# A change to a kernel

A Trainium2 kernel in raw Bass. Each change is traced through the code before it is run; then its result is given, and at the end why.

## The inputs

From the reference program:

~~~python
D_MODEL = 1024
BATCH = 1
SEQ = 256
DEPTH = 2
N_A = DEPTH // 2
N_B = DEPTH - N_A
CHUNK = 64
LEFT_CHUNKS = 8
BAND = (LEFT_CHUNKS + 1) * CHUNK
PAD = LEFT_CHUNKS * CHUNK
D_RNN = D_MODEL
LRU_BLOCKS = 8
LRU_BW = D_RNN // LRU_BLOCKS
CONV_W = 4
LRU_C = 8.0
N_HEADS = 16
HEAD_DIM = D_MODEL // N_HEADS
MAX_REL = 2 * CHUNK
MIN_REL = -(CHUNK - 1)
NREL = MAX_REL - MIN_REL + 1
D_FF = 4 * D_MODEL
EPS = 1e-6
DEPTH_2 = 1
MOBA_HEADS = 8
MOBA_HEAD_DIM = 64
MOBA_BLOCK = 256
MOBA_TOPK = 3
MOBA_QCHUNK = 64
SWA_Q_HEADS = 8
SWA_KV_HEADS = 2
SWA_HEAD_DIM = 64
SWA_WINDOW = 128
SWA_BLOCK = 128
MEM_HEADS = 4
MEM_HEAD_DIM = 128
MEM_LEN = 256
NUM_BUCKETS = 32
MAX_EXACT = NUM_BUCKETS // 2
REL_MAX_DISTANCE = 128
N_SELF_HEADS = MOBA_HEADS + SWA_Q_HEADS
FFN_HIDDEN = 2816
CONV_WIDTH = 3
RMS_EPS = 1e-6
MOBA_W = MOBA_HEADS * MOBA_HEAD_DIM
SWA_QW = SWA_Q_HEADS * SWA_HEAD_DIM
SWA_KVW = SWA_KV_HEADS * SWA_HEAD_DIM
MEM_W = MEM_HEADS * MEM_HEAD_DIM
_drawn_inputs = setup_inputs
def setup_inputs(seed=0):
    out = dict(first_inputs(seed))
    for name, value in second_inputs(seed + 1).items():
        if name != "x":
            out[name + "_2"] = value
    return out
def setup_inputs(seed=0):
    import zlib
    import numpy as np
    out = dict(_drawn_inputs(seed))
    spreads = {}
    factors = {'a_b_gate': 8.0,
     'kv_norm': 3.765,
     'k_norm': 8.0,
     'b_norm': 8.0,
     'b_q_norm': 8.0,
     'b_rel_bias': 6.947,
     'norm_ffn_post_2': 7.733,
     'norm_mem_2': 8.0,
     'swa_sinks_2': 33.808,
     'ffn_conv_b_2': 4.705,
     'norm_mix_post_2': 4.293,
     'rel_bias_2': 8.0,
     'w_branch_moba_2': 3.237,
     'w_branch_swa_2': 3.695}
    for name, (base, spread) in spreads.items():
        noise = np.random.default_rng([zlib.crc32(name.encode()), seed]).standard_normal(out[name].shape)
        drawn = base * np.exp(spread * noise) if base else spread * noise
        out[name] = __import__('jax').numpy.asarray(drawn.astype(out[name].dtype))
    for name, factor in factors.items():
        out[name] = (out[name] * factor).astype(out[name].dtype)
    return out
~~~

## The kernel

This version passes the check below. Parts that the changes do not touch are left out, as marked.

~~~python
from contextlib import ExitStack
import numpy as np
import concourse.bass as bass
from concourse import mybir
F32 = mybir.dt.float32
F32R = mybir.dt.float32r
ALU = mybir.AluOpType
ACT = mybir.ActivationFunctionType
AX_X = mybir.AxisListType.X
P = 128
T = 256
TT = T // P
D = 1024
KT = D // P
EPS = 1e-6
# ... lines 16 to 21 left out
SLOTS = 4
LEAD = 3
UNIT = 2048
U_REC, U_GATE, U_LRU = [0, 1, 2, 3], [4, 6, 7, 8], 5
# ... lines 26 to 33 left out
U_TWO = U_SWQ + (U_BR[1], U_BR[1] + 1)
# ... lines 35 to 39 left out
G_REC, G_GATE, G_MEMK = [0, 2, 4, 6], [8, 10, 12, 14], 16
# ... lines 41 to 45 left out
def steps_of_units():
    n = []
    for u in range(N_UNITS):
# ... lines 49 to 59 left out
        elif u >= U_FFN:
            v = u - U_FFN
            n.append(2 if v < 2 or (v < N_UNITS - U_FFN - 1 and (v - 2) % 3 < 2) else 1)
        else:
            n.append(1)
# ... lines 65 to 67 left out
def LANDED(u):
    return 16 * (u // SLOTS + 1) + 16 * sum(v <= u and v % SLOTS == u % SLOTS for v in U_TWO)
def BEFORE(u):
    return sum(STEPS[:u])
B_MEMV, B_VMB, B_VSW = range(3)
KQ_K0, KQ_Q0, KQ_Q1, KQ_K1 = range(4)
# ... lines 74 to 81 stand in the diff
XT_OF = [n + sum(d < n for d in DEFERRED) for n in range(7)]
DS_MLP0, DS_KQV, DS_MLP1, DS_FFN, DS_MIX = 0, 2, 4, 6, 8
def bank_of(g):
    if g in (G_MLP0, G_MLP0 + 1, G_MLP1, G_MLP1 + 1, G_QMB, G_QMB + 1):
        return 4 + 2 * (g % 2)
    if g in [f + i for f in (G_REC[0], G_FFN) for i in range(2)]:
        return 4 + g % 2
    for b in G_BR:
        if b <= g < b + 8:
            return (1, 0, 2, 3)[(g - b) % 4]
    return g % 2 if G_G2[0] <= g < G_FFN else g % 4
# ... lines 93 to 96 left out
R_ANORM, R_KV, R_B, R_MLP, R_MIX, R_FFN, R_MEM, R_CB, R_CW, R_LAM, R_BG = 0, 8, 16, 24, 40, 48, 56, 64, 72, 104, 112
NT = FFN * 2 // P
def bass_blocks(nc, A, out):
# ... lines 100 to 149 left out
    with ctx:
        def sb(name, shape, dt=F32):
            return ctx.enter_context(nc.sbuf_tensor(name, shape, dt))
        def sem(name):
            return ctx.enter_context(nc.semaphore(name))
        bias_rows = nc.dram_tensor("bias_rows", [32, 384], F32, kind="Internal").ap()
        raw = sb("raw", [P, SLOTS, UNIT])
        whi = sb("whi", [P, SLOTS, UNIT], F32R)
        wlo = sb("wlo", [P, SLOTS, UNIT], F32R)
        res = sb("res", [P, TT, D])
        XA = sb("XA", [P, KT, 2, T], F32R)
# ... lines 161 to 164 left out
        ident = sb("ident", [P, P])
        vecs = sb("vecs", [P, P])
# ... lines 167 to 174 left out
        ss = sb("ss", [P, 64])
        rstd = sb("rstd", [P, 32])
        mhalf = sb("mhalf", [P, 32])
        smax = sb("smax", [P, 4, 2])
        snmax = sb("snmax", [P, 4, 2])
# ... lines 180 to 188 left out
        PS = ctx.enter_context(nc.psum_tensor("PS", [P, 8, 512], F32))
        def area(o, n):
            return arena[:, o:o + n]
        S = [2048 * i for i in range(5)]
        XRO = 5 * 2048
        AO = XRO + 2072
        xn = area(S[0], 2048).rearrange("p (t n) -> p t n", t=TT)
# ... lines 196 to 200 left out
        av = area(AO, 2048).rearrange("p (k n) -> p k n", k=8)
# ... lines 202 to 224 left out
        junk = area(S[4], 2048).rearrange("p (t n) -> p t n", t=TT)
        rows_in = area(S[1], 512).rearrange("p (k n) -> p k n", k=4)
# ... lines 227 to 229 left out
        s_landed = [sem(f"landed{i}") for i in range(SLOTS)]
        s_hi = sem("split_hi")
        s_lo = sem("split_lo")
        s_step = sem("pe_steps")
# ... lines 234 to 237 left out
        s_ss, s_rstd = sem("sumsq"), sem("rstd_ready")
        s_ms, s_rms = sem("meansq_kq"), sem("rootmeansq_kq")
        s_xn, s_xnT = sem("xn_ready"), sem("xn_transposed")
        s_xhi, s_xlo = sem("x_hi"), sem("x_lo")
        s_chain = sem("dve_chain")
        s_achain = sem("act_chain")
        s_pchain = sem("pool_chain")
        s_const = sem("constants")
        s_ident = sem("identity")
        s_small, s_tables = sem("small_loads"), sem("bias_table_loads")
# ... lines 248 to 253 stand in the diff
        s_ew = sem("bias_rows_written")
        s_b1l, s_b1 = sem("bias1_loaded"), sem("bias1_masked")
        s_b2l, s_b2 = sem("bias2_loaded"), sem("bias2_masked")
        s_sp0, s_sp1, s_spz, s_cc = sem("softplus_in"), sem("softplus_in2"), sem("softplus_exp"), sem("decay_scale")
        s_convd, s_ch, s_cl = sem("conv_done"), sem("conv_hi"), sem("conv_lo")
        s_lru = sem("lru_gates")
# ... lines 260 to 281 left out
        W8 = lambda w, s: w[:, s, :].rearrange("p (k n) -> p k n", k=KT)
        W2 = lambda w, s: w[:, s, :].rearrange("p (k n) -> p k n", k=2)
        W4 = lambda w, s: w[:, s, :].rearrange("p (k n) -> p k n", k=4)
        def swq(w, s, j):
            v = w[:, s, :]
            return (v.rearrange("p (k j h n) -> p k j h n", k=KT, j=2, h=2)[:, :, j],
                    v.rearrange("p (k h j n) -> p k h j n", k=KT, h=2, j=2)[:, :, :, j])
        def mlp_base(layer):
            return (U_MLP0, G_MLP0, 0) if layer == 0 else (U_MLP1, G_MLP1, 16)
        def out_of(H):
            return H // 2 if H < 32 else 16 + (H - 32)
        def ends_out(H):
# ... lines 294 to 301 stand in the diff
            return PS[:, b:b + 2, P * (k % 4):P * (k % 4) + P]
        def resT(k):
            b, c = 2 * (k // 4) + k % 2, T * (k // 2 % 2)
            return PS[:, b, c:c + T]
        def place_of(H):
            if H < 32:
# ... lines 308 to 320 left out
        KV_BANKS = {U_K: (4, 6), U_V: (5, 7), U_K1: (5, 7), U_V1: (4, 6)}
        Q_BANKS = ((4, 0), (6, 1))
        KQT_BANKS = {KQ_K0: (2, 3), KQ_Q0: (2, 3), KQ_Q1: (5, 7), KQ_K1: (5, 7)}
        def pieces(bank0=4):
            return [(t, c, bank0 + 2 * t + c) for t in range(TT) for c in range(2)]
# ... lines 326 to 356 stand in the diff
                sp.dma_start(res[:, t, :], A["x"][0][P * t:P * t + P, :]).then_inc(s_x[t], 16)
            def load(u, slot, value):
                if value is not None:
                    sp.wait_ge(s_lo, value)
                dst = raw[:, slot, :].rearrange("p (k n) -> p k n", k=4 if u in U_TWO[2:] else w_units[u].shape[1])
                if u == 0:
                    for h in range(2):
                        sp.dma_start(dst[:, 4 * h:4 * h + 4, :], w_units[u][:, 4 * h:4 * h + 4, :])\
                          .then_inc(s_landed[slot] if h else s_w0, 16)
                    return
                if u in U_TWO[2:]:
                    for e in range(2):
                        sp.dma_start(dst[64 * e:64 * e + 64], w_units[u][e]).then_inc(s_landed[slot], 16)
                    return
                if u in U_SWQ:
                    for h in range(2):
                        sp.dma_start(dst[:, :, P * h:P * h + P], w_units[u][:, :, h, :]).then_inc(s_landed[slot], 16)
                    return
                sp.dma_start(dst, w_units[u]).then_inc(s_landed[slot], 16)
# ... lines 376 to 383 stand in the diff
            for i, (t, c, _) in enumerate(pieces()):
                sp.wait_ge(s_add, 4 * A_FFN + i + 1)
                at = slice(512 * c, 512 * c + 512)
                sp.dma_start(out[0, P * t:P * t + P, at], res[:, t, at]).then_inc(s_out, 16)
            sp.wait_ge(s_out, 16 * 4)
        @block.gpsimd
        def _(pool):
            pool.memset(ident[:], 0.0).then_inc(s_ident, 1)
            pool.wait_ge(s_ident, 1)
            pool.affine_select(out=ident[:], in_=ident[:], compare_op=ALU.not_equal, fill=1.0, base=0,
# ... lines 394 to 399 stand in the diff
                chain[0] += 1
                ins.then_inc(s_pchain, 1)
                pool.wait_ge(s_pchain, chain[0])
            def roots(b):
                for t in range(TT):
                    pool.wait_ge(s_ss, SUMS[b] + 2 * t + 2)
                    link(pool.tensor_scalar(ss[:, 4 + t:5 + t], ss[:, 2 * t:2 * t + 1], ss[:, 2 * t + 1:2 * t + 2], EPS,
# ... lines 407 to 413 stand in the diff
                    pool.tensor_tensor(dsc[:, col + t:col + t + 1], ss[:, 4 + t:5 + t], power[:, 0:1], ALU.pow)\
                        .then_inc(s_rstd, 1)
# ... lines 416 to 422 stand in the diff
                pool.dma_start(dst, src).then_inc(s_tables, 16)
            pool.wait_ge(s_sp1, 1)
            link(pool.tensor_tensor(sp_a[:], sp_b[:], sp_b[:], ALU.mult))
            TERMS = 9
            link(pool.tensor_scalar(cneg[:], sp_a[:], 2.0 / (2 * TERMS + 1), 2.0 / (2 * TERMS - 1), ALU.mult, ALU.add))
            for n in range(TERMS - 2, -1, -1):
                link(pool.tensor_tensor(cneg[:], cneg[:], sp_a[:], ALU.mult))
                link(pool.tensor_scalar(cneg[:], cneg[:], 1.0, 2.0 / (2 * n + 1), ALU.mult, ALU.add))
            link(pool.tensor_tensor(cneg[:], cneg[:], sp_b[:], ALU.mult))
            link(pool.tensor_tensor(cneg[:], cneg[:], sp_c[:], ALU.add))
            link(pool.tensor_scalar(cpos[:], cneg[:], LRU_C, 0.0, ALU.mult, ALU.add))
            pool.tensor_scalar(cneg[:], cneg[:], -LRU_C, 0.0, ALU.mult, ALU.add).then_inc(s_cc, 1)
# ... lines 435 to 449 left out
            for r in range(4):
                pool.wait_ge(s_ms, r + 1)
                link(pool.tensor_scalar(kss[:, r % 2, :], kss[:, r % 2, :], EPS, 0.0, ALU.add, ALU.add))
                pool.tensor_tensor(krs[:, r % 2, :], kss[:, r % 2, :], mhalf[:, 0:16], ALU.pow).then_inc(s_rms, 1)
# ... lines 454 to 462 left out
            for b in (1, 2):
# ... lines 464 to 467 left out
                for k in range(8):
                    g = G_BR[b] + k
                    pool.wait_ge(s_evac, g + 1)
                    pool.tensor_tensor(merged[:, k, :], merged[:, k, :], ubr[:, g % 4, :], ALU.add).then_inc(s_sum, 1)
# ... lines 472 to 476 left out
            pool.tensor_tensor(dsc[:, DS_FFN:DS_FFN + 2], ss[:, 12:14], mhalf[:, 0:2], ALU.pow).then_inc(s_rstd, 2)
            roots(SQ_POST[1])
        @block.scalar
        def _(act):
            chain = [0]
            def link(ins):
                chain[0] += 1
                ins.then_inc(s_achain, 1)
                act.wait_ge(s_achain, chain[0])
            def split(u, it=0, units=0, steps=0, part=None):
                if u is None or u >= N_UNITS:
                    return
                s = u % SLOTS
                act.wait_ge(s_landed[s], it * (16 * units // SLOTS) + LANDED(u))
                if u >= SLOTS:
                    act.wait_ge(s_step, it * steps + AFTER[u - SLOTS])
                if u in U_SWQ:
                    act.activation(swq(whi, s, 0)[0], swq(raw, s, 0)[1], ACT.Copy)
                    act.activation(swq(whi, s, 1)[0], swq(raw, s, 1)[1], ACT.Copy).then_inc(s_hi, 1)
                    return
                if part is not None:
                    c = UNIT // 2 * part
                    ins = act.activation(whi[:, s, c:c + UNIT // 2], raw[:, s, c:c + UNIT // 2], ACT.Copy)
                    if part == 1:
                        ins.then_inc(s_hi, 1)
                    elif u in HALVED:
                        ins.then_inc(s_whh, 1)
                    return
                act.activation(whi[:, s, :], raw[:, s, :], ACT.Copy).then_inc(s_hi, 1)
            def evac(g, step, dst, func=ACT.Copy, scale=1.0):
                act.wait_ge(s_step, step)
                act.activation(dst, PS[:, bank_of(g), 0:T], func, scale=scale).then_inc(s_evac, 1)
            def unit_a(u, g, dsts, func=ACT.Copy, scale=1.0):
                split(u + LEAD)
                for m, dst in enumerate(dsts):
                    evac(g + m, BEFORE(u) + m + 1, dst, func, scale)
            def unit_b(u):
                split(u + LEAD)
            def squares(b, src, ready):
                for i, (t, c, bank) in enumerate(pieces()):
# ... lines 517 to 523 stand in the diff
                return lambda i: act.wait_ge(s_add, 4 * product + i + 1)
            def norm(n, src, outs, ready, bank=0):
                squares(SQ_NORM[n], src, ready)
                norm_hi(n, outs, bank)
            def lift_hi(n, outs, u_last):
                i = 0
                for o, (X, row) in enumerate(outs):
                    if o == 1:
                        act.wait_ge(s_step, AFTER[u_last])
                    for k in range(KT):
                        if o == 0 and k % 4 == 0:
                            act.wait_ge(s_xnT, XT_OF[n] + k // 4 + 1)
                        if i >= 2:
                            act.wait_ge(s_xlo, NORM_HI[n] + i - 1)
                        act.activation(X[:, k, 0, :], resT(k), ACT.Copy,
                                       scale=vecs[:, row + k:row + k + 1]).then_inc(s_xhi, 1)
                        i += 1
            def squares_res(b):
                for t, c, _ in pieces_c():
                    at = slice(512 * c, 512 * c + 512)
                    act.activation(xn[:, t, at], res[:, t, at], ACT.Square, scale=D ** -0.5,
                                   accum_out=ss[:, 2 * t + c:2 * t + c + 1]).then_inc(s_ss, 1)
            def norm_hi(n, outs, bank=0):
                act.wait_ge(s_xnT, XT_OF[n] + 1)
                i = 0
                for X, row in outs:
                    for k in KO:
                        if i >= 2:
                            act.wait_ge(s_xlo, NORM_HI[n] + i - 1)
# ... lines 553 to 567 stand in the diff
                if k >= 2:
# ... lines 569 to 578 stand in the diff
            def rec_unit(i):
                u, g = U_REC[i], G_REC[i]
                split(u + LEAD)
                for m, k in enumerate((2 * i, 2 * i + 1)):
                    act.wait_ge(s_step, BEFORE(u) + m + 1)
                    v = PS[:, bank_of(g + m), 0:T]
                    act.activation(xrec[:, k, 3:3 + T], v, ACT.Copy)
                    act.activation(xc[:, k, :], v, ACT.Identity, scale=vecs[:, R_CW + 24 + k:R_CW + 25 + k],
                                   bias=vecs[:, R_CB + k:R_CB + k + 1]).then_inc(s_evac, 1)
            def conv_hi(i):
                for k in (2 * i, 2 * i + 1):
                    act.wait_ge(s_convd, k + 1)
                    act.activation(XB[:, k, 0, :], xc[:, k, :], ACT.Copy).then_inc(s_ch, 1)
# ... lines 592 to 594 left out
            def decay(h):
                act.wait_ge(s_lru, 8)
                act.wait_ge(s_cc, 1)
                for n in range(4 * h, 4 * h + 4):
                    act.activation(av[:, n, :], rg[:, n, :], ACT.Exp, scale=cneg[:, n:n + 1]).then_inc(s_a, 1)
                for n in range(4 * h, 4 * h + 4):
                    act.activation(rg[:, n, :], rg[:, n, :], ACT.Tanh, scale=cpos[:, n:n + 1]).then_inc(s_a, 1)
# ... lines 602 to 608 left out
            squares(SQ_NORM[1], xn, lambda i: act.wait_ge(s_mem, 16))
# ... lines 610 to 613 left out
            for n in range(8):
                act.wait_ge(s_step, BEFORE(U_LRU) + n + 1)
# ... lines 616 to 684 left out
            def kq_evac(r):
                act.wait_ge(s_kqT, r + 1)
                isq = r in (KQ_Q0, KQ_Q1)
                dst, k0 = (qT if isq else kT), 4 * (r >= KQ_Q1)
# ... lines 689 to 691 left out
            def values_out(u, c):
                act.wait_ge(s_step, AFTER[u + 1])
                act.activation(vtok[:, 0, 512 * c:512 * c + 512], PS[:, KV_BANKS[u][0], :], ACT.Copy,
                               scale=dsc[:, DS_KQV:DS_KQV + 1]).then_inc(s_vev, 1)
# ... lines 696 to 708 left out
            def exps(H):
                pr, _, r = place_of(H)
                act.wait_ge(s_max, H + 1)
                if H < 32:
                    act.activation(pr[:, 0:P], pr[:, 0:P], ACT.Exp, bias=snmax[:, r, 0:1],
                                   accum_out=ssum[:, r, 0:1])
                    ins = act.activation(pr[:, P:3 * P], pr[:, P:3 * P], ACT.Exp, bias=snmax[:, r, 1:2],
                                         accum_out=ssum[:, r, 1:2])
# ... lines 717 to 821 left out
            def squares_post(t, ready):
                for i, (_, c, bank) in list(enumerate(pieces()))[2 * t:2 * t + 2]:
                    ready(i)
                    act.activation(junk[:, t, 512 * c:512 * c + 512], PS[:, bank, :], ACT.Square, scale=D ** -0.5,
                                   accum_out=ss[:, i:i + 1]).then_inc(s_ss, 1)
            def squares_ffn(t):
                for i, (_, c, _) in list(enumerate(pieces()))[2 * t:2 * t + 2]:
                    act.wait_ge(s_add, 4 * A_OUT2 + i + 1)
                    at = slice(512 * c, 512 * c + 512)
                    act.activation(junk[:, t, at], res[:, t, at], ACT.Square, scale=D ** -0.5,
                                   accum_out=ss[:, 8 + i:9 + i]).then_inc(s_ssf, 1)
# ... lines 833 to 863 left out
        def _(pe):
            def group(g, slot, m, view, ktiles, X, it=0, groups=0, k0=0, xready=None):
                if g >= ring_of(g):
                    pe.wait_ge(s_evac, it * groups + g - ring_of(g) + 1)
                hi, lo = view(whi, slot), view(wlo, slot)
                for i, k in enumerate(KO if ktiles == KT else range(ktiles)):
                    if xready is not None:
                        pe.wait_ge(s_xlo, xready + i + 1)
                    for w, part in ((hi, 0), (hi, 1), (lo, 0)):
                        ins = pe.matmul(PS[:, bank_of(g), 0:T], w[:, k, P * m:P * m + P], X[:, k0 + k, part, :],
                                        start=(i == 0 and part == 0 and w is hi), stop=(i == ktiles - 1 and w is lo),
                                        skip_group_check=True)
# ... lines 876 to 888 left out
            def first_up(u, g, n, second_half):
# ... lines 890 to 892 left out
                hi, lo = W8(whi, u % SLOTS), W8(wlo, u % SLOTS)
                for k in range(KT):
                    if k == 2:
                        second_half()
                    pe.wait_ge(s_xlo, NORM_HI[n] + k + 1)
                    for m in range(2):
                        for w, part in ((hi, 0), (hi, 1), (lo, 0)):
                            ins = pe.matmul(PS[:, bank_of(g + m), 0:T], w[:, k, P * m:P * m + P], XA[:, k, part, :],
                                            start=(k == 0 and part == 0 and w is hi), stop=(k == KT - 1 and w is lo),
                                            skip_group_check=True)
                        if k == KT - 1:
                            ins.then_inc(s_step, 1)
            def tokens(slot, view, ktiles, X, k0, bank, n, first, last, c0=0, width=512, pieces_=False, lift=None):
                hi, lo = view(whi, slot), view(wlo, slot)
                def add(t, c, k, part, w, opens, closes):
                    return pe.matmul(PS[:, bank + n * t + c, 0:width], X[:, k0 + k, part, P * t:P * t + P],
                                     w[:, k, c0 + 512 * c:c0 + 512 * c + width], start=opens, stop=closes,
                                     skip_group_check=True)
                if last and pieces_:
# ... lines 912 to 919 left out
                    ins.then_inc(s_step, 1)
# ... lines 921 to 927 left out
                ins.then_inc(s_step, 1)
            def layer_b(u, X, bank=4, pieces_=True, ready=None, lift=None):
                for i in range(4):
                    have(u + i)
                    if ready is not None:
                        ready(i)
                    tokens((u + i) % SLOTS, W2, 2, X, 2 * i, bank, 2, i == 0, i == 3, pieces_=pieces_,
                           lift=lift)
            def norm_T(n, bank=0):
                for t in range(TT):
                    pe.wait_ge(s_xn, XN_OF[n] + t + 1)
                    for k in range(KT):
                        ins = pe.transpose(PS[:, bank + t + 2 * (k // 4), P * (k % 4):P * (k % 4) + P],
                                           xn[:, t, P * k:P * k + P], ident[:])
                ins.then_inc(s_xnT, 1)
            def keep_warm(n):
                for _ in range(n):
# ... lines 945 to 978 stand in the diff
            s = U_LRU % SLOTS
            for n in range(8):
                pe.wait_ge(s_cl, n + 1)
                if n >= 4:
                    pe.wait_ge(s_lru, n - 3)
                for e in range(2):
                    w, wl = W8(whi, s)[:, n, P * e:P * e + P], W8(wlo, s)[:, n, P * e:P * e + P]
                    dst = PS[:, 4 + n % 4, T * e:T * e + T]
                    pe.matmul(dst, w, XB[:, n, 0, :], start=(e == 0), stop=False, skip_group_check=True)
                    pe.matmul(dst, w, XB[:, n, 1, :], start=False, stop=False, skip_group_check=True)
                    ins = pe.matmul(dst, wl, XB[:, n, 0, :], start=False, stop=(e == 1), skip_group_check=True)
                ins.then_inc(s_step, 1)
# ... lines 991 to 1002 left out
            layer_b(U_ROUT, XA, ready=lambda i: pe.wait_ge(s_yl, i // 2 + 1), lift=A_ROUT)
# ... lines 1004 to 1031 left out
            def half_columns(u, i, X, k):
                t_banks = KV_BANKS[u]
                hi, lo = W4(whi, (u + i) % SLOTS), W4(wlo, (u + i) % SLOTS)
# ... lines 1035 to 1066 left out
            for i in range(4):
                have(U_Q + i)
                hi, lo = W2(whi, (U_Q + i) % SLOTS), W2(wlo, (U_Q + i) % SLOTS)
# ... lines 1070 to 1088 left out
            def score_pair(p):
# ... lines 1090 to 1092 left out
                for last in range(2):
                    for H in (A, B):
                        at, bank, n = 64 * (H % 2), score_bank(H), H // 2 if H < 16 else H // 2 % 4
                        q = (qT if H < 16 else qT_mb if H < 24 else qT_sw)[at:at + 64, n, :]
                        k = kT_sw[at:at + 64, :] if H >= 24 else (kT if H < 16 else kT_mb)[at:at + 64, n, :]
                        if not last:
                            pe.matmul(PS[:, bank, 0:P], q[:, 0:P], k[:, 0:P], start=True, stop=False,
                                      skip_group_check=True)
                        else:
                            pe.matmul(PS[:, bank, P:3 * P], q[:, P:T], k[:, :], start=False, stop=True,
                                      skip_group_check=True).then_inc(s_S, 1)
            def pv_pair(p):
# ... lines 1105 to 1108 left out
                for last in range(2):
                    for H in (A, B):
                        lo, pT = 64 * (H % 2), place_of(H)[1]
# ... lines 1112 to 1129 left out
            CAUSAL = [0, P, 2 * P]
            FULL = [0, 2 * P, P, 3 * P]
# ... lines 1132 to 1282 left out
            def out2_piece(i, t, c):
                s = (U_OUT2 + i) % SLOTS
                hi, lo = W2(whi, s), W2(wlo, s)
# ... lines 1286 to 1343 left out
        def _(dve):
            chain = [0]
            def link(ins):
                chain[0] += 1
                ins.then_inc(s_chain, 1)
                dve.wait_ge(s_chain, chain[0])
            def split(u, it=0, units=0, part=None):
                if u is None or u >= N_UNITS:
                    return
                s = u % SLOTS
                if part == 0:
                    dve.wait_ge(s_whh, HALVED.index(u) + 1)
                else:
                    dve.wait_ge(s_hi, it * units + u + 1)
                if part is not None:
                    c = slice(UNIT // 2 * part, UNIT // 2 * part + UNIT // 2)
                    ins = dve.tensor_tensor(wlo[:, s, c], raw[:, s, c], whi[:, s, c].bitcast(F32), ALU.subtract)
                    if part == 1:
                        ins.then_inc(s_lo, 1)
                    return
                if u in U_SWQ:
                    for j in range(2):
                        ins = dve.tensor_tensor(swq(wlo, s, j)[0], swq(raw, s, j)[1], swq(whi, s, j)[0].bitcast(F32),
                                                ALU.subtract)
                    ins.then_inc(s_lo, 1)
                    return
                dve.tensor_tensor(wlo[:, s, :], raw[:, s, :], whi[:, s, :].bitcast(F32), ALU.subtract).then_inc(s_lo, 1)
            def norm(n, src, outs, late=None, bank=0):
                for t in range(TT):
                    dve.wait_ge(s_rstd, ROOTS[SQ_NORM[n]] + t + 1)
                    dve.tensor_scalar(xn[:, t, :], src[:, t, :], rstd[:, t:t + 1], None, ALU.mult).then_inc(s_xn, 1)
                if outs:
                    norm_lo(n, outs, bank, late)
            def add_lift(product, u_last, n, outs, late, scale=None):
                def add(i):
                    t, c, bank = pieces_c()[i]
                    dve.wait_ge(*((s_tok, 3 * product + i + 1) if i < 3 else (s_step, AFTER[u_last])))
                    v = res[:, t, 512 * c:512 * c + 512]
                    if scale is None:
                        dve.tensor_tensor(v, v, PS[:, bank, :], ALU.add).then_inc(s_add, 1)
                    else:
                        dve.scalar_tensor_tensor(v, PS[:, bank, :], dsc[:, scale + t:scale + t + 1], v, ALU.mult,
                                                 ALU.add).then_inc(s_add, 1)
                if scale is not None:
                    dve.wait_ge(s_rstd, ROOTS[SQ_NORM[2 if scale == DS_MLP0 else 4]] + TT)
# ... lines 1389 to 1391 left out
                for o, (X, row) in enumerate(outs):
                    if o == 1:
                        split(late)
                    for k in range(KT):
# ... lines 1396 to 1399 left out
                        dve.scalar_tensor_tensor(X[:, k, 1, :], resT(k), vecs[:, row + k:row + k + 1],
                                                 X[:, k, 0, :].bitcast(F32), ALU.mult, ALU.subtract).then_inc(s_xlo, 1)
                if len(outs) == 1:
                    split(late)
            def norm_lo(n, outs, bank=0, late=None):
                i = NORM_HI[n]
                for o, (X, row) in enumerate(outs):
                    if o == 1:
                        split(late)
                    for k in KO:
                        i += 1
                        dve.wait_ge(s_xhi, i)
                        hi, lo = (X[:, k, j, :].rearrange("p (t n) -> p t n", t=TT) for j in range(2))
                        dve.scalar_tensor_tensor(lo, xnT(bank, k), vecs[:, row + k:row + k + 1], hi.bitcast(F32),
                                                 ALU.mult, ALU.subtract).then_inc(s_xlo, 1)
                if late is not None and len(outs) == 1:
                    split(late)
            def add_out(product, u_last, scale):
                for i, (t, c, bank) in enumerate(pieces()):
                    dve.wait_ge(*((s_tok, 3 * product + i + 1) if i < 3 else (s_step, AFTER[u_last])))
# ... lines 1420 to 1441 stand in the diff
            link(dve.tensor_scalar(sp_c[:], sp_c[:], 0.0, None, ALU.max))
            split(2)
            dve.wait_ge(s_spz, 1)
            link(dve.tensor_scalar(sp_a[:], sp_b[:], 2.0, None, ALU.add))
            link(dve.reciprocal(sp_a[:], sp_a[:]))
# ... lines 1447 to 1453 left out
            def conv(i):
                dve.wait_ge(s_evac, G_REC[i] + 2)
                for w in range(3):
                    for k in (2 * i, 2 * i + 1):
                        ins = dve.scalar_tensor_tensor(xc[:, k, :], xrec[:, k, w:w + T],
                                                       vecs[:, R_CW + 8 * w + k:R_CW + 8 * w + k + 1], xc[:, k, :],
                                                       ALU.mult, ALU.add)
                        if w == 2:
                            ins.then_inc(s_convd, 1)
                    if w < 2:
                        link(ins)
            def conv_lo(i):
                for k in (2 * i, 2 * i + 1):
                    dve.wait_ge(s_ch, k + 1)
                    dve.tensor_tensor(XB[:, k, 1, :], xc[:, k, :], XB[:, k, 0, :].bitcast(F32), ALU.subtract)\
                       .then_inc(s_cl, 1)
            for i in range(4):
                split(U_REC[i] + LEAD)
# ... lines 1472 to 1479 stand in the diff
                return v[:, 4 * h:4 * h + 4, :].rearrange("p a b -> p (a b)")
            def scale2(h):
                dve.wait_ge(s_a, 8 * h + 4)
                link(dve.tensor_tensor(half(sq, h), half(av, h), half(av, h), ALU.mult))
                dve.wait_ge(s_a, 8 * h + 8)
                dve.scalar_tensor_tensor(half(rg, h), half(sq, h), 1.0, half(rg, h), ALU.add, ALU.mult).then_inc(s_q, 1)
            def y_lo(k):
                dve.wait_ge(s_yh, k + 1)
                dve.tensor_tensor(XA[:, 4 * k:4 * k + 4, 1, :], xc[:, 4 * k:4 * k + 4, :],
                                  XA[:, 4 * k:4 * k + 4, 0, :].bitcast(F32), ALU.subtract).then_inc(s_yl, 1)
            def scan(h):
                dve.wait_ge(s_sq, h + 1)
                dve.wait_ge(s_ix, h + 1)
                link(dve.tensor_tensor(half(ig, h), half(ig, h), half(rg, h), ALU.mult))
# ... lines 1494 to 1506 left out
            dve.wait_ge(s_step, AFTER[U_GATE[3]])
# ... lines 1508 to 1514 left out
            dve.wait_ge(s_step, AFTER[U_MEMV + 1])
# ... lines 1516 to 1520 left out
            def mlp(layer):
                u0, g0, p0 = mlp_base(layer)
                def relu2(g, dst, it=0):
                    dve.wait_ge(s_relu, it * 4 + 2 * p0 + g - g0 + 1)
                    dve.scalar_tensor_tensor(dst, PS[:, bank_of(g), 0:T], 0.0, dst, ALU.max, ALU.mult).then_inc(s_evac, 1)
                def hid_lo(j, it=0):
                    dve.wait_ge(s_hh, it * 2 + p0 + j + 1)
                    k = 2 * (j % 2)
                    dve.tensor_tensor(XB[:, k:k + 2, 1, :], up[:, j % 2], XB[:, k:k + 2, 0, :].bitcast(F32),
                                      ALU.subtract).then_inc(s_hl, 1)
# ... lines 1531 to 1833 left out
    arrays, A = {}, {}
# ... lines 1835 to 1838 left out
        A[name] = nc.dram_tensor(f"in_{name}", a.shape, _mybir.dt.from_np(a.dtype), kind="ExternalInput").ap()
# ... lines 1840 to 1843 left out
~~~

## The check

Each version is built for the chip and then run in the instruction-level simulator with its race detector on. The run must end, and the outputs must be finite and agree with the reference within bounds. A version can fail by a data race, a semaphore race, a deadlock, NaN or inf, wrong values, a read of memory that it has not written, or a refusal by the build. The simulator fills memory that was never written with NaN and refuses most reads of bytes that still belong to an earlier tile.

## Change 1, to the kernel above

~~~diff
--- before.py
+++ after.py
@@ -74,8 +74,8 @@
 A_ROUT, A_MLP0, A_O, A_MLP1, A_OUT2, A_FFN = range(6)
 SQ_NORM = [0, 1, 2, 3, 4, 5, 7]
 SQ_POST = [6, 8]
-ROOTS = [2 * i for i in range(9)]
-SUMS = [4 * i for i in range(7)] + [None, 28]
+ROOTS = [None] + [2 * i for i in range(8)]
+SUMS = [None] + [4 * i for i in range(6)] + [None, 24]
 KO = [0, 4, 1, 5, 2, 6, 3, 7]
 DEFERRED = (2, 3, 4, 5)
 XN_OF = [2 * (n - sum(d < n for d in DEFERRED)) for n in range(7)]
@@ -248,6 +248,9 @@
         s_x = [sem(f"x_loaded{t}") for t in range(TT)]
         s_w0 = sem("first_unit_half_landed")
         s_hi0, s_lo0, s_gain = sem("first_unit_half_hi"), sem("first_unit_half_lo"), sem("norm_gains")
+        s_an, s_anT, s_sq0 = sem("a_norm_loaded"), sem("a_norm_transposed"), sem("first_squares")
+        s_zero, s_vecs = sem("zero_ready"), sem("vectors_copied")
+        s_sq1, s_root0, s_smallp = sem("first_squares_dve"), sem("first_root"), sem("small_loads_pool")
         s_mem = sem("mem_loaded")
         s_vT, s_vec = sem("vectors_transposed"), sem("vectors_ready")
         s_e1, s_eps, s_e2 = sem("rel_rows"), sem("rel_psum"), sem("rel_rows2")
@@ -294,8 +297,8 @@
             return H >= 32 or H % 2 == 1
         def attn_dst(o):
             return (XB, o) if o < 8 else (XB, (o - 8) % 8)
-        BY_SP, BY_ACT = 7, 11
-        WARM_UP, WARM_KEEP = 18, 4
+        N_SMALL, N_SMALL_POOL = 10, 7
+        WARM_UP, WARM_BETWEEN, WARM_KEEP = 15, 3, 3
         ubr = area(S[2], 1024).rearrange("p (b n) -> p b n", b=4)
         def xnT(bank, k):
             b = bank + 2 * (k // 4)
@@ -326,31 +329,21 @@
         def pieces_c(bank0=4):
             return [(t, c, bank0 + 2 * t + c) for c in range(2) for t in range(TT)]
         NORM_HI = [8 * n + (8 if n > 3 else 0) for n in range(8)]
-        small_loads = []
-        def small(dst, src):
-            small_loads.append(lambda queue: queue.dma_start(dst, src).then_inc(s_small, 16))
+        def row_of(A_):
+            return A_.rearrange("a n -> (a n)") if len(A_.shape) == 2 else A_
         def vec(name, row, n):
-            src = A[name].rearrange("a n -> (a n)") if len(A[name].shape) == 2 else A[name]
-            small(rows_in[row:row + n, 0, :], src.rearrange("(k n) -> k n", n=P))
-        vec("a_norm", R_ANORM, 8)
-        vec("kv_norm", R_KV, 8)
-        vec("b_norm", R_B, 8)
-        vec("mlp_norm", R_MLP, 16)
-        vec("norm_mix_pre_2", R_MIX, 8)
-        vec("norm_ffn_pre_2", R_FFN, 8)
-        vec("norm_mem_2", R_MEM, 8)
-        vec("a_conv_b", R_CB, 8)
-        small(rows_in[R_CW:R_CW + 32, 0, :], A["a_conv_w"][0].rearrange("w (k n) -> (w k) n", n=P))
-        vec("a_lambda", R_LAM, 8)
-        small(rows_in[R_BG:R_BG + 16, 0, :], A["a_b_gate"][0].rearrange("b (k n) -> (b k) n", n=P))
+            return rows_in[row:row + n, 0, :], row_of(A[name]).rearrange("(k n) -> k n", n=P)
         fw = A["ffn_conv_w_2"][0].rearrange("w (k n) -> (w k) n", n=P)
-        small(rows_in[0:88, 1, :], fw[0:88])
-        small(rows_in[0:44, 2, :], fw[88:132])
-        small(rows_in[44:88, 2, :], A["ffn_conv_b_2"][0].rearrange("(k n) -> k n", n=P))
-        for r, name in enumerate(("k_norm", "b_q_norm")):
-            src = A[name] if r == 0 else A[name][0]
-            for half_ in range(2):
-                small(rows_in[r:r + 1, 3, 64 * half_:64 * half_ + 64], src.rearrange("(a n) -> a n", a=1))
+        SMALL_BY_ACT = (vec("a_conv_b", R_CB, 8),
+                        (rows_in[R_CW:R_CW + 32, 0, :], A["a_conv_w"][0].rearrange("w (k n) -> (w k) n", n=P)),
+                        vec("a_lambda", R_LAM, 8),
+                        (rows_in[R_BG:R_BG + 16, 0, :], A["a_b_gate"][0].rearrange("b (k n) -> (b k) n", n=P)))
+        SMALL_BY_SP = (vec("kv_norm", R_KV, 8), vec("b_norm", R_B, 8), vec("mlp_norm", R_MLP, 16),
+                       vec("norm_mix_pre_2", R_MIX, 8), vec("norm_ffn_pre_2", R_FFN, 8), vec("norm_mem_2", R_MEM, 8))
+        SMALL_BY_POOL = [(rows_in[0:88, 1, :], fw[0:88]), (rows_in[0:44, 2, :], fw[88:132]),
+                         (rows_in[44:88, 2, :], A["ffn_conv_b_2"][0].rearrange("(k n) -> k n", n=P))]
+        for r, src in enumerate((A["k_norm"], A["b_q_norm"][0])):
+            SMALL_BY_POOL += [(rows_in[r:r + 1, 3, 64 * e:64 * e + 64], src.rearrange("(a n) -> a n", a=1)) for e in range(2)]
         @block.sync
         def _(sp):
             for t in range(TT):
@@ -376,8 +369,8 @@
             for u in range(N_UNITS):
                 load(u, u % SLOTS, u - SLOTS + 1 if u >= SLOTS else None)
                 if u == 0:
-                    for load_small in small_loads[:BY_SP]:
-                        load_small(sp)
+                    for dst, src in SMALL_BY_SP:
+                        sp.dma_start(dst, src).then_inc(s_small, 16)
                 if u == 3:
                     sp.wait_ge(s_xnT, 1)
                     sp.dma_start(xn, A["mem_2"][0].rearrange("(t p) n -> p t n", p=P)).then_inc(s_mem, 16)
@@ -394,6 +387,8 @@
                                pattern=[[-1, P]], channel_multiplier=1).then_inc(s_ident, 1)
             pool.memset(mone[:], -1.0)
             pool.memset(mhalf[:], -0.5).then_inc(s_const, 1)
+            for dst, src in SMALL_BY_POOL:
+                pool.dma_start(dst, src).then_inc(s_smallp, 16)
             pool.wait_ge(s_const, 1)
             chain = [0]
             def link(ins):
@@ -407,7 +402,7 @@
                                             ALU.add, ALU.add))
                     pool.tensor_tensor(rstd[:, t:t + 1], ss[:, 4 + t:5 + t], mhalf[:, 0:1], ALU.pow).then_inc(s_rstd, 1)
             def roots_deferred(b, col, power):
-                pool.wait_ge(s_ss, 4 * b + 4)
+                pool.wait_ge(s_ss, SUMS[b] + 4)
                 for t in range(TT):
                     link(pool.tensor_scalar(ss[:, 4 + t:5 + t], ss[:, 2 * t:2 * t + 1], ss[:, 2 * t + 1:2 * t + 2], EPS,
                                             ALU.add, ALU.add))
@@ -416,7 +411,12 @@
             def toeplitz(dst, row0, heads):
                 src = bass.AP(bias_rows.tensor, row0 * 384 + 1, [[1, P], [384, heads], [1, T]])
                 return pool.dma_start(dst, src)
-            roots(SQ_NORM[0])
+            for t in range(TT):
+                pool.wait_ge(s_sq0, t + 1)
+                pool.wait_ge(s_sq1, t + 1)
+                link(pool.tensor_scalar(ss[:, 4 + t:5 + t], ss[:, 2 * t:2 * t + 1], ss[:, 2 * t + 1:2 * t + 2], EPS, ALU.add,
+                                        ALU.add))
+                pool.tensor_tensor(rstd[:, t:t + 1], ss[:, 4 + t:5 + t], mhalf[:, 0:1], ALU.pow).then_inc(s_root0, 1)
             TABLES = ((erow[0:16, 0, 65:65 + NREL], A["b_rel_bias"][0]), (relb[0:32, :], A["rel_bias_2"]),
                       (onehot[0:32, :], A["bucket_onehot"]), (sinks[:], A["swa_sinks_2"][0].partition_broadcast(P)))
             for dst, src in TABLES:
@@ -517,7 +517,7 @@
                     ready(i)
                     v = PS[:, bank, :] if src is None else src[:, t, 512 * c:512 * c + 512]
                     junk = xn[:, t, 512 * c:512 * c + 512] if src is None else PS[:, bank, :]
-                    if b in (SQ_NORM[0], SQ_NORM[1]):
+                    if b == SQ_NORM[1]:
                         junk = av[:, 2 * i:2 * i + 2, :].rearrange("p a b -> p (a b)")
                     act.activation(junk, v, ACT.Square, scale=D ** -0.5, accum_out=ss[:, i:i + 1]).then_inc(s_ss, 1)
             def added(product):
@@ -553,15 +553,23 @@
                         act.activation(X[:, k, 0, :].rearrange("p (t n) -> p t n", t=TT), xnT(bank, k), ACT.Copy,
                                        scale=vecs[:, row + k:row + k + 1]).then_inc(s_xhi, 1)
                         i += 1
-            for load_small in small_loads[BY_SP:]:
-                load_small(act)
-            squares(SQ_NORM[0], res, lambda i: act.wait_ge(s_x[i // 2], 16))
-            for h, done in enumerate((s_hi0, s_hi)):
-                act.wait_ge(s_landed[0] if h else s_w0, 16)
+            dst, src = vec("a_norm", R_ANORM, 8)
+            act.dma_start(dst, src).then_inc(s_an, 16)
+            act.wait_ge(s_zero, 1)
+            act.activation(snmax[:, 0, 0:1], smax[:, 0, 0:1], ACT.Square)
+            for dst, src in SMALL_BY_ACT:
+                act.dma_start(dst, src).then_inc(s_small, 16)
+            def first_half(w, h, done):
                 at = slice(UNIT // 2 * h, UNIT // 2 * h + UNIT // 2)
-                act.activation(whi[:, 0, at], raw[:, 0, at], ACT.Copy).then_inc(done, 1)
-            act.wait_ge(s_vT, 1)
-            act.activation(vecs[:], PS[:, 6, 0:P], ACT.Copy).then_inc(s_gain, 1)
+                act.activation(whi[:, w, at], raw[:, w, at], ACT.Copy).then_inc(done, 1)
+            for t in range(TT):
+                act.wait_ge(s_x[t], 16)
+                act.activation(av[:, 4 * t:4 * t + 2, :].rearrange("p a b -> p (a b)"), res[:, t, 0:512], ACT.Square,
+                               scale=D ** -0.5, accum_out=ss[:, 2 * t:2 * t + 1]).then_inc(s_sq0, 1)
+            act.wait_ge(s_w0, 16)
+            first_half(0, 0, s_hi0)
+            act.wait_ge(s_anT, 1)
+            act.activation(vecs[:, R_ANORM:R_ANORM + 8], PS[:, 6, 448:456], ACT.Copy).then_inc(s_gain, 1)
             act.wait_ge(s_gain, 1)
             act.wait_ge(s_xnT, XT_OF[0] + 1)
             for k in range(KT):
@@ -569,10 +577,16 @@
                     act.wait_ge(s_xlo, NORM_HI[0] + k - 1)
                 act.activation(XA[:, k, 0, :], resT(k), ACT.Copy, scale=vecs[:, R_ANORM + k:R_ANORM + k + 1])\
                    .then_inc(s_xhi, 1)
-                if k == 4:
-                    split(1, part=0)
-            split(1, part=1)
+                if k == 3:
+                    act.wait_ge(s_landed[0], 16)
+                    first_half(0, 1, s_hi)
+            act.wait_ge(s_landed[1], 16)
+            first_half(1, 0, s_hi0)
+            first_half(1, 1, s_hi)
             split(2)
+            act.wait_ge(s_vT, 1)
+            act.activation(vecs[:, 8:P], PS[:, 6, 8:P], ACT.Copy).then_inc(s_vecs, 1)
+            act.wait_ge(s_vecs, 1)
             act.wait_ge(s_vec, 1)
             act.wait_ge(s_sp0, 1)
             act.activation(sp_b[:], sp_a[:], ACT.Exp, scale=-1.0).then_inc(s_spz, 1)
@@ -945,34 +959,42 @@
                     pe.matmul(PS[:, 7, 0:P], ident[:], ident[:], start=True, stop=True, skip_group_check=True)
             pe.wait_ge(s_ident, 2)
             keep_warm(WARM_UP)
+            pe.wait_ge(s_an, 16)
+            pe.transpose(PS[:, 6, 448:456], rows_in[0:8, 0, :], ident[0:8, 0:8]).then_inc(s_anT, 1)
             for t in range(TT):
                 pe.wait_ge(s_xn, XN_OF[0] + t + 1)
                 for k in range(KT):
                     ins = pe.transpose(resT(k)[:, P * t:P * t + P], xn[:, t, P * k:P * k + P], ident[:])
                 if t == 0:
-                    pe.wait_ge(s_small, 16 * (BY_SP + BY_ACT))
+                    keep_warm(WARM_BETWEEN)
+            ins.then_inc(s_xnT, 1)
+            keep_warm(WARM_KEEP)
+            for u in range(2):
+                g = G_REC[u]
+                hi, lo = W8(whi, u % SLOTS), W8(wlo, u % SLOTS)
+                for k in range(KT):
+                    if k % 4 == 0:
+                        pe.wait_ge(*((s_lo0, u + 1) if k == 0 else (s_lo, u + 1)))
+                    if u == 0:
+                        pe.wait_ge(s_xlo, NORM_HI[0] + k + 1)
+                    for m in range(2):
+                        for w, part in ((hi, 0), (hi, 1), (lo, 0)):
+                            ins = pe.matmul(PS[:, bank_of(g + m), 0:T], w[:, k, P * m:P * m + P], XA[:, k, part, :],
+                                            start=(k == 0 and part == 0 and w is hi), stop=(k == KT - 1 and w is lo),
+                                            skip_group_check=True)
+                        if k == KT - 1:
+                            ins.then_inc(s_step, 1)
+                if u == 0:
+                    pe.wait_ge(s_small, 16 * N_SMALL)
+                    pe.wait_ge(s_smallp, 16 * N_SMALL_POOL)
+                    pe.wait_ge(s_gain, 1)
                     pe.transpose(PS[:, 6, 0:P], rows_in[:, 0, :], ident[:])
                     for r in range(2):
                         pe.transpose(PS[:, 6, P + 88 * r:P + 88 * r + 88], rows_in[0:88, 1 + r, :], ident[0:88, 0:88])
                     pe.transpose(PS[:, 6, 384:386], rows_in[0:2, 3, :], ident[0:2, 0:2]).then_inc(s_vT, 1)
-            ins.then_inc(s_xnT, 1)
-            keep_warm(WARM_KEEP)
-            u, g = U_REC[0], G_REC[0]
-            hi, lo = W8(whi, u % SLOTS), W8(wlo, u % SLOTS)
-            for k in range(KT):
-                if k % 4 == 0:
-                    pe.wait_ge(*((s_lo0, 1) if k == 0 else (s_lo, u + 1)))
-                pe.wait_ge(s_xlo, NORM_HI[0] + k + 1)
-                for m in range(2):
-                    for w, part in ((hi, 0), (hi, 1), (lo, 0)):
-                        ins = pe.matmul(PS[:, bank_of(g + m), 0:T], w[:, k, P * m:P * m + P], XA[:, k, part, :],
-                                        start=(k == 0 and part == 0 and w is hi), stop=(k == KT - 1 and w is lo),
-                                        skip_group_check=True)
-                    if k == KT - 1:
-                        ins.then_inc(s_step, 1)
             pe.wait_ge(s_tables, 16 * 4)
             pe.matmul(PS[0:16, 7, 0:384], relb[0:32, :], onehot[0:32, :], start=True, stop=True).then_inc(s_eps, 1)
-            for i in range(1, 4):
+            for i in range(2, 4):
                 unit_a(U_REC[i], G_REC[i])
             unit_a(U_GATE[0], G_GATE[0])
             have(U_LRU)
@@ -1420,22 +1442,38 @@
                     v = res[:, t, 512 * c:512 * c + 512]
                     dve.scalar_tensor_tensor(v, PS[:, bank, :], dsc[:, scale + t:scale + t + 1], v, ALU.mult,
                                              ALU.add).then_inc(s_add, 1)
+            dve.memset(smax[:, 0, 0:1], 0.0).then_inc(s_zero, 1)
             dve.memset(xrec[:, :, 0:3], 0.0)
-            norm(0, res, [])
+            def first_squares(t):
+                dve.wait_ge(s_x[t], 16)
+                v = res[:, t, 512:1024]
+                junk = av[:, 4 * t + 2:4 * t + 4, :].rearrange("p a b -> p (a b)")
+                dve.tensor_tensor_reduce(junk, v, v, 1.0 / D, 0.0, ALU.mult, ALU.add, ss[:, 2 * t + 1:2 * t + 2])\
+                   .then_inc(s_sq1, 1)
+            for t in range(TT):
+                first_squares(t)
+            for t in range(TT):
+                dve.wait_ge(s_root0, t + 1)
+                dve.tensor_scalar(xn[:, t, :], res[:, t, :], rstd[:, t:t + 1], None, ALU.mult).then_inc(s_xn, 1)
+            def first_lo(u, h, ready, done):
+                dve.wait_ge(ready, u + 1)
+                at = slice(UNIT // 2 * h, UNIT // 2 * h + UNIT // 2)
+                dve.tensor_tensor(wlo[:, u, at], raw[:, u, at], whi[:, u, at].bitcast(F32), ALU.subtract).then_inc(done, 1)
             for h, (ready, done) in enumerate(((s_hi0, s_lo0), (s_hi, s_lo))):
-                dve.wait_ge(ready, 1)
-                at = slice(UNIT // 2 * h, UNIT // 2 * h + UNIT // 2)
-                dve.tensor_tensor(wlo[:, 0, at], raw[:, 0, at], whi[:, 0, at].bitcast(F32), ALU.subtract).then_inc(done, 1)
+                first_lo(0, h, ready, done)
                 if h == 0:
                     dve.wait_ge(s_gain, 1)
                 for k in range(4 * h, 4 * h + 4):
                     dve.wait_ge(s_xhi, NORM_HI[0] + k + 1)
                     dve.scalar_tensor_tensor(XA[:, k, 1, :], resT(k), vecs[:, R_ANORM + k:R_ANORM + k + 1],
                                              XA[:, k, 0, :].bitcast(F32), ALU.mult, ALU.subtract).then_inc(s_xlo, 1)
-            split(1)
+            first_lo(1, 0, s_hi0, s_lo0)
+            first_lo(1, 1, s_hi, s_lo)
+            dve.wait_ge(s_vT, 1)
             dve.tensor_copy(fvec[:, :, :], PS[:, 6, P:P + 176].rearrange("p (a b) -> p a b", a=2))
             dve.tensor_copy(headg[:, 0:1], PS[:, 6, 384:385])
             dve.tensor_scalar(headg[:, 1:2], PS[:, 6, 385:386], 0.125, None, ALU.mult).then_inc(s_vec, 1)
+            dve.wait_ge(s_vecs, 1)
             lam = vecs[:, R_LAM:R_LAM + 8]
             link(dve.tensor_scalar(sp_c[:], lam, -1.0, None, ALU.mult))
             dve.tensor_tensor(sp_a[:], lam, sp_c[:], ALU.max).then_inc(s_sp0, 1)
@@ -1472,8 +1510,8 @@
                 conv(i)
                 if i:
                     conv_lo(i - 1)
+            conv_lo(3)
             split(U_GATE[0] + LEAD)
-            conv_lo(3)
             norm(1, xn, [])
             split(U_LRU + LEAD)
             def half(v, h):
~~~

### Trace

1. The hunks in order.
- Constants: `ROOTS` and `SUMS` lose norm 0, so `s_rstd` targets drop by 2 and `s_ss` targets by 4.
- New semaphores `s_an`, `s_anT`, `s_sq0`, `s_sq1`, `s_root0`, `s_zero`, `s_vecs`, `s_smallp`.
- `N_SMALL`=10, `N_SMALL_POOL`=7, new warm-up counts.
- The loads into `rows_in` become three lists (ACT 4, SP 6, Pool 7); `a_norm` stands apart.
- SP issues its six on `s_small`.
- Pool issues seven on `s_smallp`.
- `roots_deferred` waits `SUMS[b] + 4`.
- Pool's first roots wait `s_sq0` and `s_sq1` and raise `s_root0`.
- `squares`: only norm 1 uses `av` as junk.
- ACT start: `a_norm` DMA, dummy Square `smax` to `snmax`, squares of columns 0:512, `vecs[:, 0:8]` from bank 6 columns 448:456.
- ACT: halves of units 0 and 1, late copy `vecs[:, 8:P]`.
- PE: new transpose into bank 6, units 0 and 1 in one loop, the four vector transposes after unit 0.
- DVE: memset of `smax`, `tensor_tensor_reduce` on columns 512:1024, `first_lo`, waits on `s_vT` and `s_vecs`.
- DVE: `conv_lo(3)` moves ahead of `split(U_GATE[0] + LEAD)`.

2. Counts of `s_ss` and `s_rstd`. Do the shifted tables match? The removed `squares(SQ_NORM[0], ...)` gave four `s_ss` increments and `roots(0)` gave two `s_rstd` increments. New `SUMS` is [None, 0, 4, 8, 12, 16, 20, None, 24] against the old 4, 8, ..., 24, None, 28, so each entry is 4 lower. `ROOTS[b]` is 2(b-1), and `ROOTS[7]`=12, `ROOTS[8]`=14. The literal `4 * b + 4` is replaced: for b=2 it waited 12 and now waits 8. The printed users agree. Other waits on these two semaphores lie in lines left out.

3. DMA counts. `s_small` receives 6 + 4 = 10 transfers, 160, and PE waits `16 * N_SMALL` = 160. `s_smallp` receives 3 + 2·2 = 7, 112, and PE waits 112. With `a_norm` the total is 18, the old 7 + 11. Each wait is for the full sum, so no partial count can meet it. The Pool DMAs write disjoint parts of `rows_in`: rows 0:88 of column 1, rows 0:44 and 44:88 of column 2, four halves of column 3.

4. First norm. For t=0 ACT writes `av[:, 0:2]` and `ss[:, 0]`, DVE writes `av[:, 2:4]` and `ss[:, 1]`; for t=1 ACT writes `av[:, 4:6]` and `ss[:, 2]`, DVE `av[:, 6:8]` and `ss[:, 3]`. These are disjoint, and both engines wait `s_x[t]` 16. ACT sums (x·D^-0.5)², DVE sums x·x with factor `1.0 / D`, so the halves add to the mean square if the arguments mean what their order suggests. Pool waits both semaphores at t+1, links, then raises `s_root0`, which DVE awaits before reading `rstd[:, t]`. The Trainium skill does not say whether `tensor_tensor_reduce` takes this argument order, nor when its increment fires against the accumulator write. All operands are fp32 SBUF starting at partition 0. This stays an open risk, not a finding.

5. Later writes of `av` and `ss`. ACT's `squares(SQ_NORM[1], ...)` overwrites DVE's junk and `ss[:, 1]`, `ss[:, 3]`. ACT has by then waited `s_xnT` 1, which follows `s_xn` 2, `s_root0` 2 and `s_sq1` 2. That chain orders both the junk writes and Pool's reads.

6. Dummy Square. `smax[:, 0, 0:1]` is set by DVE's memset and ACT waits `s_zero` 1, so the read is of written bytes. The write to `snmax[:, 0, 0:1]` carries no increment. Later ACT instructions do, and the Trainium skill (PSUM) describes the ScalarE queue as strict FIFO. The later writers of `snmax` are left out.

7. Bank 6. Who touches it, and when? PE writes 448:456 after `s_an` 16 and `s_ident` 2, from `rows_in[0:8, 0, :]` ([8,128] to [128,8], fp32). ACT reads after `s_anT` 1 and raises `s_gain`. PE's later transposes wait `s_gain` 1 and both load sums; the one of `rows_in[:, 0, :]` also reads rows 0:8, landed under `s_an`, and rows 8:128 are covered up to `R_BG` + 16 = 128. Meanwhile `resT(k)` uses banks 0 to 3, unit 0 (g=0,1) banks 4 and 5, unit 1 (g=2,3) banks 2 and 3, warm-up bank 7. PE leaves bank 6 alone in that stretch.

8. The readers after `s_vT`. ACT does `act.wait_ge(s_vT, 1)` and reads `PS[:, 6, 8:P]`. DVE does `dve.wait_ge(s_vT, 1)` and reads `PS[:, 6, P:P + 176]`, 384:385 and 385:386. Is one ordered behind the other? DVE's last wait on ACT before its copies is `s_hi` 2 in `first_lo(1, 1, ...)`, raised before ACT's `split(2)` and before the `vecs` copy. `dve.wait_ge(s_vecs, 1)` stands after the three DVE reads. On ACT, `act.wait_ge(s_vec, 1)` stands after its copy. Before its copy ACT waits on `s_landed[2]` and `s_vT` only, besides earlier `s_xlo` values. In the passing version ACT's single read ended in `s_gain`, which DVE awaited before its copies; the new second read has no such wait. The Trainium skill (PSUM) states that two engines on one bank and quadrant at once collide, read against read and on disjoint columns included, and that colliding readers get wrong data. Both reads span all 128 partitions of bank 6 and both are released by the same increment. This is an unordered PSUM bank conflict.

9. Unit 1 writing banks 2 and 3. These hold `resT(4..7)`. The removed `unit_a` path is replaced by waits `s_lo0` 2 and `s_lo` 2. Unit 0 waited `s_xlo` up to 8, each following `s_xhi` k+1, so both engines' reads of `resT` are complete before unit 1 starts.

10. Split counts. `s_hi0` goes 1, 2 (units 0 and 1, first halves); `s_hi` goes 1, 2, then 3 by `split(2)`. `first_lo` waits u+1 and `s_lo0`, `s_lo` follow likewise. `LANDED(0)`=`LANDED(1)`=16. The old `split(1, part=0)` raised `s_whh` only if 1 is in `HALVED`; old DVE used whole `split(1)`, and `HALVED` is left out.

11. Deadlock? ACT at k=3 waits `s_landed[0]`, a DMA. DVE h=1 waits `s_hi` 1, raised after k=3, which needs `s_xlo` 2 from h=0. ACT k=5 needs `s_xlo` 4, k=6 needs 5, available after `s_hi` 1. `s_vT` needs unit 0 only, which needs `s_xlo` 8 and `s_lo` 1, all before either engine's `s_vT` wait. PE unit 1 needs `s_lo0` 2 from DVE before its `s_vT` wait. No cycle forms.

12. `conv_lo(3)` waits `s_ch` 7 and 8 from ACT's `conv_hi(3)`. Its place relative to ACT's `split(7)` is in lines left out; `s_convd` 8 is already raised by `conv(3)`. ACT's readers of `vecs[:, 8:]` follow `s_vecs`, as does DVE's `lam`.

13. Weighing. Counts, written bytes and progress close on printed lines. The one fault shown is step 8: ACT and DVE read bank 6 with no order between them, on every schedule. The build risk of step 4 rests on nothing printed. The uncertainty is whether the race detector flags a read against a read. The forecast is a data race by PSUM bank conflict.

Verdict before the run: it fails with a data race (chance of passing: 35 in 100).

### Result

The version failed with a data race.

~~~text
PsumBankConflict: PSUM bank conflict (core 0): Activation READ(PS) and the earlier DVE READ(PS) both use PSUM bank 6, partitions 0-31, and nothing orders them: the earlier instruction is DVE instruction #23 and engine Activation is only synchronized with DVE instructions through #18.
Prior Instruction I-7710 : DVE TensorScalarPtr out=[dt.float32@headg_set+1:[[2, 128], [1, 1]]] in=[dt.float32@PS_set+3457:[[4096, 128], [1, 1]], 0.125] op0=AluOpType.mult reverse0=False op1=AluOpType.bypass reverse1=False apply_transpose=False is_tensor_scalar_addr=False is_scalar_tensor_tensor=False is_tensor_tensor_scan=False negate_second_output=False  update:S[vectors_ready]++1
Current Instruction I-644 : ACT Activation wait:S[vectors_transposed]>=1 out=[dt.float32@vecs_set+8:[[128, 128], [1, 120]]] in=[dt.float32@PS_set+3080:[[4096, 128], [1, 120]], 0, 1, 0] func=ActivationFunctionType.Copy  update:S[vectors_copied]++1
~~~

## Trying a fix

Step 8 found this fault. The current instruction is ACT's copy of `PS[:, 6, 8:P]`, raising `vectors_copied`. The prior one, DVE instruction #23, is the `headg[:, 1:2]` read of column 385, and ACT is synchronized with DVE only through #18. The misplaced line is `dve.wait_ge(s_vecs, 1)`.

~~~diff
--- before.py
+++ after.py
@@ -1471,8 +1471,8 @@
             first_lo(1, 1, s_hi, s_lo)
             dve.wait_ge(s_vT, 1)
+            dve.wait_ge(s_vecs, 1)
             dve.tensor_copy(fvec[:, :, :], PS[:, 6, P:P + 176].rearrange("p (a b) -> p a b", a=2))
             dve.tensor_copy(headg[:, 0:1], PS[:, 6, 384:385])
             dve.tensor_scalar(headg[:, 1:2], PS[:, 6, 385:386], 0.125, None, ALU.mult).then_inc(s_vec, 1)
-            dve.wait_ge(s_vecs, 1)
             lam = vecs[:, R_LAM:R_LAM + 8]
             link(dve.tensor_scalar(sp_c[:], lam, -1.0, None, ALU.mult))
~~~

`s_vecs` is raised by ACT's bank 6 copy, so all three DVE reads now follow it, and `lam` stays covered. ACT's path to that copy needs `s_landed[2]`, `s_vT` and `s_xlo` values raised earlier; its waits on `s_vec` and `s_sp0` come afterwards, so no cycle forms. No count changes. What remains is a second fault in left-out lines, such as a literal `s_ss` or `s_rstd` target, or the moved `conv_lo(3)`. Chance of passing: 85 in 100.

The patched version passed the check.

The pass confirms that ACT's copy is now ordered before DVE's three bank 6 reads and that no second fault shows in the simulator; the patched version was not run on a chip. The patch cures the fault: the three reads now wait for ACT's copy, and with it for ACT's earlier `split(2)`, which DVE awaited before `lam` in any case. The kept `s_vT` wait is redundant, since `s_vecs` follows it. In change 1 without this patch, raising `act.wait_ge(s_vec, 1)` above ACT's copy would also order them; together with the patch it would deadlock, since each engine would wait for the other.

## Why change 1 failed

The deciding rule comes from the Trainium skill (PSUM): two engines must not use one bank and quadrant at once, even read against read on disjoint columns. In the earlier passing kernel ACT's only read of the transposed vectors raised `s_gain`, which DVE awaited before its copies. By that page a chip raises `PSUM_COLLISION` (status 1004) and mostly returns wrong data when such reads overlap in time.

The trace in hindsight. Step 8 decided it, with the right bank, readers and lost `s_gain` guard. One phrase there is false: ACT waits "on `s_landed[2]` and `s_vT` only, besides earlier `s_xlo` values". It also waits `s_zero`, `s_x`, `s_w0`, `s_anT`, `s_gain`, `s_xnT`, `s_landed[0]` and `s_landed[1]`; none follows DVE's bank 6 reads, so the finding stands. The message settles step 13's doubt: read against read is flagged. The patched version's simulator pass settles step 4's doubt on building `tensor_tensor_reduce` and its argument order. Steps 2, 6, 10 and 12 rested on left-out lines, as did step 7's banks 2 and 3 and step 9's dropped `unit_a` waits, so step 13's claim that counts, written bytes and progress close on printed lines is too strong. Step 11's claim that `s_vT` "needs unit 0 only" is false: PE also waits `s_small`, `s_smallp` and `s_gain` before those transposes, and none of the three closes a cycle.

To carry over. When a change moves or splits an access to PSUM, find every access by another engine to the same bank and quadrant, reads as well as writes. Of each such pair one must be ordered after the other's completion, directly or through a chain of waits, even on disjoint columns; waiting on the same TensorE semaphore does not order two readers.
